# A change to a kernel

A Trainium2 kernel in Tile. Each change is traced through the code before it is run; then its result is given, and at the end why.

## The inputs

From the reference program:

~~~python
D_MODEL = 1024
BATCH = 1
SEQ = 1024
DEPTH = 2
MIX_WIDTH = D_MODEL
ATTN_WIDTH = MIX_WIDTH // 2
POOL_WIDTH = MIX_WIDTH - ATTN_WIDTH
HEAD_DIM = 64
N_HEADS = ATTN_WIDTH // HEAD_DIM
N_KV_HEADS = 2
GROUP = N_HEADS // N_KV_HEADS
KV_WIDTH = N_KV_HEADS * HEAD_DIM
WINDOW = 128
BLOCK = 128
ROT_DIM = HEAD_DIM // 4
ROPE_THETA = 500000.0
POOL_WINDOWS = (2, 4, 8, 16)
N_POOL_GROUPS = len(POOL_WINDOWS)
POOL_GROUP_WIDTH = POOL_WIDTH // N_POOL_GROUPS
IN_WIDTH = ATTN_WIDTH + 2 * KV_WIDTH + POOL_WIDTH
D_FF = ((int(np.ceil(8 * D_MODEL / 3)) + 255) // 256) * 256
N_MOD = 6
EPS = 1e-6
NEG_INF = -1e30
kernel_name = "hybrid_swa_sink_pool_swiglu_block"
_drawn_inputs = setup_inputs
def setup_inputs(seed: int = 0) -> dict:
    key = jax.random.key(seed)
    ks = jax.random.split(key, 20)
    f32 = jnp.float32
    def nrm(k, shape, scale):
        return jax.random.normal(k, shape, f32) * scale
    x = jax.random.normal(ks[0], (BATCH, SEQ, D_MODEL), f32)
    c = jax.random.normal(ks[1], (BATCH, D_MODEL), f32)
    offsets = jax.random.randint(ks[2], (BATCH, 1), 0, 4096, dtype=jnp.int32)
    positions = (offsets + jnp.arange(SEQ, dtype=jnp.int32)[None, :]).astype(jnp.int32)
    return {
        "x": x,
        "c": c,
        "positions": positions,
        "ada_w": nrm(ks[3], (DEPTH, D_MODEL, N_MOD * D_MODEL), D_MODEL ** -0.5),
        "ada_b": nrm(ks[4], (DEPTH, N_MOD * D_MODEL), 0.02),
        "w_in": nrm(ks[5], (DEPTH, D_MODEL, IN_WIDTH), D_MODEL ** -0.5),
        "b_in": nrm(ks[6], (DEPTH, IN_WIDTH), 0.02),
        "sinks": nrm(ks[7], (DEPTH, N_HEADS), 1.0),
        "pool_w": nrm(ks[8], (DEPTH, N_POOL_GROUPS, POOL_GROUP_WIDTH, POOL_GROUP_WIDTH), POOL_GROUP_WIDTH ** -0.5),
        "pool_scale": 1.0 + nrm(ks[9], (DEPTH, POOL_WIDTH), 0.1),
        "w_out": nrm(ks[10], (DEPTH, MIX_WIDTH, D_MODEL), MIX_WIDTH ** -0.5),
        "w_gate": nrm(ks[11], (DEPTH, D_MODEL, D_FF), D_MODEL ** -0.5),
        "w_up": nrm(ks[12], (DEPTH, D_MODEL, D_FF), D_MODEL ** -0.5),
        "w_down": nrm(ks[13], (DEPTH, D_FF, D_MODEL), D_FF ** -0.5),
        "g_pre_mix": 1.0 + nrm(ks[14], (DEPTH, D_MODEL), 0.02),
        "g_post_mix": 1.0 + nrm(ks[15], (DEPTH, D_MODEL), 0.02),
        "g_pre_ffn": 1.0 + nrm(ks[16], (DEPTH, D_MODEL), 0.02),
        "g_post_ffn": 1.0 + nrm(ks[17], (DEPTH, D_MODEL), 0.02),
    }
def setup_inputs(seed=0):
    import zlib
    import numpy as np
    out = dict(_drawn_inputs(seed))
    spreads = {}
    factors = {'b_in': 4.744,
     'sinks': 8.0,
     'g_pre_mix': 4.015,
     'g_post_mix': 3.755,
     'g_pre_ffn': 3.639,
     'g_post_ffn': 4.664}
    for name, (base, spread) in spreads.items():
        noise = np.random.default_rng([zlib.crc32(name.encode()), seed]).standard_normal(out[name].shape)
        drawn = base * np.exp(spread * noise) if base else spread * noise
        out[name] = __import__('jax').numpy.asarray(drawn.astype(out[name].dtype))
    for name, factor in factors.items():
        out[name] = (out[name] * factor).astype(out[name].dtype)
    return out
~~~

## The kernel

This version passes the check below. Parts that the changes do not touch are left out, as marked.

~~~python
import math
from contextlib import ExitStack
import numpy as np
import concourse.bass as bass
import concourse.tile as tile
from concourse import mybir
from concourse.masks import make_identity
from concourse._compat import with_exitstack
F32 = mybir.dt.float32
F32R = mybir.dt.float32r
BF16 = mybir.dt.bfloat16
I32 = mybir.dt.int32
# ... lines 13 to 16 left out
P = 128
S = 1024
D = 1024
DEPTH = 2
NH = 8
NKV = 2
GRP = NH // NKV
HD = 64
ATT = NH * HD
KVW = NKV * HD
QK = ATT + KVW
QKV = ATT + 2 * KVW
# ... lines 29 to 33 left out
KD = D // P
T = 512
NT = T // P
# ... lines 37 to 42 stand in the diff
ROT = HD // 4
RH = ROT // 2
# ... lines 45 to 49 left out
    parts, rest = [], 2.0 * math.pi
    for _ in range(6):
        step = 2.0 ** (math.floor(math.log2(rest)) - 5)
        part = math.floor(rest / step) * step
# ... lines 54 to 80 left out
):
    nc = tc.nc
    const = ctx.enter_context(tc.tile_pool(name="const", bufs=1))
    small = ctx.enter_context(tc.tile_pool(name="small", bufs=1))
    sb = ctx.enter_context(tc.tile_pool(name="sb", bufs=1))
    ps = ctx.enter_context(tc.tile_pool(name="ps", bufs=1, space=PSUM))
    dr = ctx.enter_context(tc.tile_pool(name="dr", bufs=1, space=DRAM))
    SMALL = dict(junk=1, st=9, rs=8, ss=4, halo=8, rows=1, cols=2, colp=4, sk=2)
    SHARED = dict(hT=8, fn=4, raw=2, hi=3, lo=3, sa=2, sb=2, ar=2, ada=1, ph=3, G=1)
# ... lines 90 to 95 left out
    def region(name):
        if "pool" in now:
            now.pop("pool").release()
        if name:
            now.update(name=name, pool=tc.alloc_tile_pool(name=name, bufs=1, reuse_waits="tile"))
    def t_(tag, shape, dt=F32):
        if tag in SMALL:
            return small.tile(shape, dt, tag=tag, name=tag, bufs=SMALL[tag])
        if tag in SHARED:
            return sb.tile(shape, dt, tag=tag, name=tag, bufs=SHARED[tag])
        return now["pool"].tile(shape, dt, tag=tag, name=tag, bufs=REGIONS[now["name"]][tag])
    WIDE = dict(raw=2048, hi=1024, lo=1024)
    def part(tag, n=512):
        tile_, used = now.get(tag, (None, WIDE[tag]))
        if used + n > WIDE[tag]:
            tile_, used = t_(tag, [P, WIDE[tag]], F32 if tag == "raw" else F32R), 0
        now[tag] = (tile_, used + n)
        return tile_[:, used : used + n]
    region("mix")
    def acc_bank():
        return ps.tile([P, 512], F32, tag="acc", name="acc", bufs=4)
# ... lines 117 to 126 left out
    c_act = const.tile([P, KD], F32, name="c_act")
    ident_r = const.tile([P, P], F32R, name="ident")
    ident_made = nc.vector.tensor_copy(ident_r, eye)
    ident = ident_r.bitcast(F32)
# ... lines 131 to 166 left out
        for part in two_pi_parts():
# ... lines 168 to 181 left out
    recent = {}
    def split(hi, lo, src):
        a = nc.scalar.activation(hi, src, AF.Copy)
        v = nc.vector.tensor_sub(lo, src, hi.bitcast(F32))
        for ins, prev in zip((a, v), recent.get("hold", ())):
            after(ins, prev)
        recent["cast"], recent["split"] = a, v
    def weight(*srcs):
        raw = part("raw")
        for psl, view, src in srcs:
# ... lines 192 to 195 left out
        hi, lo = part("hi"), part("lo")
        split(hi, lo, raw)
        return hi, lo
    def after(ins, prev):
        tc.add_manual_dep(
            ins.ins, prev.ins.name,
            mybir.DependencyInfo(mybir.DependencyClass.NoSync, mybir.DependencyReason.DATA),
            reason="order on the same engine",
        )
    def one_ahead(makers):
        makers = iter(makers)
        held = [next(makers)()]
        def ask():
            now_ = held.pop()
            for make in makers:
                held.append(make())
                break
            return now_
# ... lines 214 to 225 stand in the diff
        z = t_("rs", [P, 8])[:, :n]
        nc.vector.tensor_scalar(a, ss, 1.0 / D, EPS, op0=ALU.mult, op1=ALU.add)
# ... lines 228 to 230 left out
        for _ in range(3):
# ... lines 232 to 236 left out
    def ada_sum(l, n0, got, whole=False):
        src = ada_w[l].rearrange("(p j) n -> p j n", j=KD)
        acc, ws = None, []
# ... lines 240 to 262 left out
    NROW = 6 * KD + 2 * KD + 4 + 4
# ... lines 264 to 266 left out
        for src, n in (
            (ada_b[l], 6 * KD), (g_pre_mix[l], KD), (g_pre_ffn[l], KD),
            (pool_scale[l], 4), (b_in[l, QKV:INW], 4),
        ):
# ... lines 271 to 274 left out
        bank = msc_bank()
        nc.tensor.transpose(bank[:, :NROW], rows, ident[:NROW, :NROW])
        cols = t_("cols", [P, NROW])
        nc.vector.tensor_copy(cols, bank[:, :NROW])
        return cols
    FIRST_BLOCKS = (
# ... lines 281 to 284 left out
        k0, nk, tags, step = FIRST_BLOCKS[b]
        cw = nk * P
        src = ada_w[0].rearrange("(p j) n -> p j n", j=KD)
        nj = KD // len(tags)
        ws = []
# ... lines 290 to 310 left out
        bank = msc_bank()[0:1, : ws[0].shape[1]]
# ... lines 312 to 318 left out
        bank = msc_bank()
# ... lines 320 to 324 left out
        for m, part in enumerate((1, 0)):
# ... lines 326 to 334 left out
    def ada_pair(l, sub, cols, ab):
        held = {}
        def close(r, hi, lo):
# ... lines 338 to 349 stand in the diff
            tv = bank[:, 0:16].rearrange("p (i m o) -> p m o i", i=4, m=2)
            for m in range(2):
# ... lines 352 to 361 left out
    def ada_columns(l, sub, cols, ab):
        def close(r, acc):
            bank = msc_bank()
            for i in range(4):
                nc.tensor.matmul(
                    bank[:, i : i + 1], acc[:, i * P : (i + 1) * P], ones[:, 0:1], start=True, stop=True
                )
            m, o = r // 2, slice(r % 2 * 4, r % 2 * 4 + 4)
            k0 = (3 * sub + 1 - m) * KD
            nc.vector.tensor_add(ab[:, m, o], bank[:, 0:4], cols[:, k0 + o.start : k0 + o.stop])
            if m == 0:
                ada_scale(ab, sub, o, cols)
        return [
            (l, (3 * sub + 1 - r // 2) * D + r % 2 * 512, lambda acc, r=r: close(r, acc), True)
# ... lines 376 to 381 stand in the diff
            n0 = (3 * sub + 2) * D + half * 512
            o = slice(half * 512, half * 512 + 512)
            gb = t_("ar", [P, 512])[0:1]
            gg = t_("ar", [P, 512])[0:1]
            nc.sync.dma_start(gb, ada_b[l : l + 1, n0 : n0 + 512])
            nc.sync.dma_start(gg, (g_post_ffn if sub else g_post_mix)[l : l + 1, o])
            bank = msc_bank()
            nc.tensor.matmul(bank[0:1, :], picks[:, 3:4], hi, start=True, stop=False)
            nc.tensor.matmul(bank[0:1, :], picks[:, 3:4], lo, start=False, stop=True)
            nc.vector.tensor_add(gb, bank[0:1, :], gb)
            nc.vector.tensor_mul(gb, gb, gg)
            nc.sync.dma_start(row[:, o], gb)
        return [
            (l, (3 * sub + 2) * D + half * 512, lambda hi, lo, half=half: close(half, hi, lo))
            for half in range(2)
        ]
    def load_gate(l, sub):
        G = t_("G", [P, D])
# ... lines 400 to 410 stand in the diff
    def square_sum(ss, t, i, src):
        junk = t_("junk", [P, 512], BF16)
        recent["square"] = nc.scalar.activation(
            junk, src, AF.Square, accum_out=ss[:, 2 * t + i : 2 * t + i + 1]
        )
# ... lines 416 to 423 left out
        ins = nc.vector.tensor_tensor_reduce(
            out=junk, in0=src, in1=src, scale=1.0, scalar=0.0, op0=ALU.mult, op1=ALU.add,
            accum_out=ss[:, 2 * t + i : 2 * t + i + 1],
        )
        after(ins, ident_made)
    def stats(xs, ss, ts=range(NT), junk=None):
# ... lines 430 to 437 left out
    def normalise(xs, rstd, into=None, cs=slice(0, D), hold=None):
        xs = [xt[:, cs] for xt in xs]
# ... lines 440 to 448 left out
    def pre_norm_raw(k, ab, prev, xs, hf=None, bank=None):
# ... lines 450 to 452 left out
        scale, shift = ab[:, 0, k : k + 1], ab[:, 1, k : k + 1]
        nc.scalar.activation(hf, bank, AF.Identity, bias=shift, scale=scale)
        return hf
    def transposed(k, prev, xs):
# ... lines 457 to 463 stand in the diff
    def pre_norm_piece(k, ab, prev, xs, keep=None, hf=None, bank=None):
        hf = pre_norm_raw(k, ab, prev, xs, hf, bank)
        if keep is not None:
            nc.sync.dma_start(keep, hf)
        both = t_("hT", [P, 2 * T], F32R)
        hi, lo = both[:, 0:T], both[:, T : 2 * T]
# ... lines 470 to 472 left out
        xs = []
        for _ in range(NT // 2):
# ... lines 475 to 478 left out
        xs = wide_tiles(tag)
# ... lines 480 to 482 left out
    def post_norm(h, fn, ss, xs):
        rstd = inv_rms(ss)
        yield
        new = dr.tile([T, D], F32, tag=f"x{h}", name=f"x{h}", bufs=2)
        sq = t_("rs", [P, 8])
        for t in range(NT):
            for i in range(2):
                cs = slice(i * 512, (i + 1) * 512)
                nc.vector.scalar_tensor_tensor(
                    fn[t][:, cs], fn[t][:, cs], rstd[:, t : t + 1], xs[t][:, cs], op0=ALU.mult, op1=ALU.add
                )
                square_sum(sq, t, i, fn[t][:, cs])
            nc.sync.dma_start(new[t * P : (t + 1) * P, :], fn[t])
            yield
        spill[h] = new
        normalise(fn, inv_rms(sq))
        yield
    def scaled_add(fn, rstd, G, xt):
        nc.vector.scalar_tensor_tensor(fn, fn, rstd, G, op0=ALU.mult, op1=ALU.mult)
        nc.vector.tensor_add(fn, fn, xt)
    def post_ffn(h, fn, ss, G, into=None):
# ... lines 504 to 528 left out
    def finish(h, t, fn, ss, G, xt=None, ahead=None):
        rstd = inv_rms(ss[:, 2 * t : 2 * t + 2]) if xt is None else inv_rms_ahead(ss[:, 2 * t : 2 * t + 1], ahead)
        rows = slice(t * P, (t + 1) * P)
        for i in range(2):
            cs = slice(i * 512, (i + 1) * 512)
            if xt is None:
                x_ = t_("ar", [P, 512])
                nc.sync.dma_start(x_, spill[h][rows, cs])
                scaled_add(fn[t][:, cs], rstd, G[:, cs], x_)
            else:
                nc.vector.scalar_tensor_tensor(
                    fn[t][:, cs], fn[t][:, cs], rstd, xt[:, cs], op0=ALU.mult, op1=ALU.add
                )
            nc.sync.dma_start(out[0, h * T + rows.start : h * T + rows.stop, cs], fn[t][:, cs])
    def natural_proj(fn, left, wsrc, ss, G):
        K = len(left)
        lows = {}
        for nh in range(2):
            cs = slice(nh * 512, (nh + 1) * 512)
            banks = [acc_bank() for _ in range(NT)]
            for k in range(K):
                wh, wl = weight(*wsrc(k, nh))
                lh = part("hi")
                if k in lows:
                    ll = lows[k]
                    nc.scalar.activation(lh, left[k], AF.Copy)
                else:
                    if nh == 0 and k < 6:
                        lows[k] = t_("uT" if k < 4 else "pt", [P, UW], F32R)[:, :T]
                    ll = lows[k] if k in lows else part("lo")
# ... lines 559 to 568 stand in the diff
        for _ in stream:
            i += 1
            for o in others:
                while o[2] * steps < o[1] * i:
                    o[2] += 1
                    next(o[0], None)
    def drain(stream):
        for _ in stream:
            pass
# ... lines 578 to 580 left out
    attn = {}
# ... lines 582 to 585 left out
    def q_rows(l, k):
        return weight((ALLP, None, w_in[l, k * P : (k + 1) * P, 0:ATT]))
    def u_rows(l, k):
# ... lines 589 to 595 stand in the diff
            if k % 2 == 0:
                wh, wl = ask()
            cs = slice(k % 2 * 256, k % 2 * 256 + 256)
            hi, lo = hT[k]
            for t in range(NT):
                first, second = t % 2 == 0, t % 2 == 1
                other = mm3(
                    dsts[t], hi[:, tiles[t]], lo[:, tiles[t]], wh[:, cs], wl[:, cs],
# ... lines 604 to 635 stand in the diff
            if h == 0:
                nc.gpsimd.memset(ut[:, 0:HALO], 0.0)
                halo = t_("halo", [P, HALO])
                nc.gpsimd.tensor_copy(halo, ut[:, T : T + HALO])
                halos[g] = halo
# ... lines 641 to 646 stand in the diff
        nr = NH + NKV
        cb, sbc = (
            tab[:, blk : blk + 1, :].rearrange("p b (o d) -> p b o d", o=2).to_broadcast([P, nr, 2, RH])
            for tab in (cos_t, sin_t)
        )
        tmp = room[:, : 2 * nr * RH].rearrange("p (n o d) -> p n o d", n=nr, o=2)
# ... lines 653 to 678 stand in the diff
        bv = bank.rearrange("p (n o k) -> p (n o) k", n=NKV, o=2)
        if blk == 0:
            attn["k", 0] = t_("sa", [P, NKV * 2, 2 * P], F32R)
        nc.scalar.activation(attn["k", blk][:, :, P : 2 * P], bv, AF.Copy)
        if blk + 1 < NB:
            nxt = t_("sa", [P, NKV * 2, 2 * P], F32R)
            nc.scalar.activation(nxt[:, :, 0:P], bv, AF.Copy)
            attn["k", blk + 1] = nxt
    def att_queries(n, qkv):
        stk = part("hi").rearrange("p (i o d) -> p i o d", i=GRP, o=2)
# ... lines 689 to 697 stand in the diff
        qT = t_("qT", [P, GRP * P], F32R)
        nc.scalar.activation(qT, bank, AF.Copy)
        return qT
    def att_seen(blk):
        return slice(0 if blk else P, 2 * P)
    def att_scores(blk, u, qT, kT, S):
        bank = msc_bank()
        cs = att_seen(blk)
# ... lines 706 to 713 stand in the diff
            nc.scalar.activation(dst, both[:, :, 0, :], AF.Copy)
        else:
            nc.gpsimd.memset(dst, NEG)
        seen = own.bitcast(I32).rearrange("p (o k) -> p o k", o=1).to_broadcast([P, 2, P])
        nc.vector.copy_predicated(dst, seen, both[:, :, 1, :])
    def att_max(S):
        mx = t_("st", [P, 8])[:, :GRP]
# ... lines 721 to 727 stand in the diff
            nc.scalar.activation(
# ... lines 729 to 741 stand in the diff
        if not blk:
            for v in views:
# ... lines 744 to 760 left out
    def att_values(blk, n, probs, cat, t):
# ... lines 762 to 764 left out
        for ck in (1, 0) if blk else (1,):
# ... lines 766 to 773 left out
            if opening:
                attn["open"] = ins
        if n == NKV - 1:
            nc.scalar.activation(
# ... lines 778 to 824 stand in the diff
        nc.sync.dma_start(raw.rearrange("p (g d) -> p g d", g=4), pool_w[l].rearrange("g c d -> c g d"))
        pwh, pwl = (t_(tag, [P, 512], F32R) for tag in ("pwh", "pwl"))
        split(pwh, pwl, raw)
        def mapped(g, hi, lo_):
            bank = msc_bank()
            sl = slice(g * P, (g + 1) * P)
# ... lines 831 to 833 left out
        late = None
        for g, w in enumerate(WINDOWS):
# ... lines 836 to 838 left out
            while width < w:
# ... lines 840 to 842 left out
                cur = nxt
# ... lines 844 to 848 left out
            if h == 0:
# ... lines 850 to 863 stand in the diff
        def wsrc(i, nh):
            k = order[i]
            cs = slice(nh * 512, (nh + 1) * 512)
            if k < GRP:
                return (
                    (slice(0, HD), None, w_out[l, k * HD : (k + 1) * HD, cs]),
                    (slice(HD, P), None, w_out[l, (GRP + k) * HD : (GRP + k + 1) * HD, cs]),
                )
            return ((ALLP, None, w_out[l, k * P : (k + 1) * P, cs]),)
        fn = [t_("fn", [P, D]) for _ in range(NT)]
        ss = t_("ss", [P, 8])
        return fn, ss, natural_proj(fn, left, wsrc, ss, G)
    HK = KD // 2
    B11, B12, B21, B22, T1, T2, T3, T4 = "b11", "b12", "b21", "b22", "t1", "t2", "t3", "t4"
    LEFTS = ("a11", "a12", "a22", "s1", "s2", "s3", "s4")
    def up_right():
# ... lines 880 to 898 left out
    def double(hi, lo, right):
        banks = [acc_bank() for _ in range(2)]
        for m, bank in enumerate(banks):
            for k in range(HK):
                sl = slice((m * HK + k) * P, (m * HK + k + 1) * P)
                mm3(bank, hi[:, sl], lo[:, sl], *right[k], k == 0, k == HK - 1)
        return banks
    def up_rows(w, l, kh, c0, c1):
        return w[l, kh * HK * P : (kh + 1) * HK * P, c0 * P : c1 * P].rearrange("(a p) n -> p a n", p=P)
    def halves_of(pair):
        return pair[:, 0:512], pair[:, 512:1024]
# ... lines 910 to 916 stand in the diff
            for half, w in zip(halves_of(raw), (w_gate, w_up)):
                nc.sync.dma_start(half.rearrange("p (a b) -> p a b", b=P), up_rows(w, l, kh, 2 * p, 2 * p + 1))
# ... lines 919 to 922 left out
        for i, (p, kh) in enumerate(jobs):
# ... lines 924 to 931 stand in the diff
                    nc.scalar.activation(xm, bank, AF.Copy)
# ... lines 933 to 943 left out
        for kh in range(2):
# ... lines 945 to 975 left out
        bank = times(a11, T2)
# ... lines 977 to 980 left out
        bank = times(a11, T3)
        added(U, bank, X)
        yield
        bank = times(a21, T1)
# ... lines 985 to 989 left out
        bank = times(a12, B22)
# ... lines 991 to 999 left out
        bank = times(a22, T4)
# ... lines 1001 to 1006 left out
    DOWN_GROUPS = [(0, 1)] + [(p, p + 2) for p in range(1, NPAIR, 2)]
# ... lines 1008 to 1010 left out
        def load(name, g):
            odd, dh = int(name[1]) - 1, int(name[2]) - 1
            p0, p1 = DOWN_GROUPS[g]
            tag = "hT" if name == B11 else ("one_" if p1 == 1 else "two_") + name
            w = t_(tag, [P, p1 - p0, 512])
            wd[name].append(w)
            return nc.sync.dma_start(w, rows[odd][:, p0:p1, dh * 512 : (dh + 1) * 512])
# ... lines 1018 to 1020 left out
        raw, lh, ll = (
            part(tag, 2 * w).rearrange("p (i n) -> p i n", n=w)[:, :n, :] for tag in ("raw", "hi", "lo")
        )
# ... lines 1024 to 1027 left out
        left = left_of(kept["a11"], *DOWN_GROUPS[0], 0, T)
# ... lines 1029 to 1059 left out
        jobs = [
            ("p1", "a11", b11.__getitem__, e1), ("p2", "a12", b21.__getitem__, e2),
            ("p5", "s1", combine(b12, b12, b11), e5), ("p6", "s2", combine(b12, b22, b12), e6),
            ("p3", "s4", b22.__getitem__, e3), ("p7", "s3", combine(b22, b12, b11), e7),
            ("p4", "a22", None, e4),
        ]
        right4 = combine(b21, b21, b12)
        def products(name, g, lh, ll, rights, banks, ts, evict, t0=None):
# ... lines 1068 to 1104 left out
        name, a, _, evict = jobs[-1]
# ... lines 1106 to 1128 left out
        return dict(cols=cols_of(rows or load_col_rows(l)), abm=t_("colp", [P, 2, KD]), abf=t_("colp", [P, 2, KD]))
    def layer_rows(l, d):
        bq = t_("bqkv", [P, QKV])
# ... lines 1132 to 1139 left out
    xs = x0
# ... lines 1141 to 1143 left out
    par = layer_cols(0, rows0)
    acc = ada_first_row(wss[0])
# ... lines 1146 to 1154 left out
        bank = transposed(k0, None, xs)
# ... lines 1156 to 1162 left out
    acc = ada_first_row(wss[1])
    recent["hold"] = recent["cast"], recent["split"]
    rest = []
# ... lines 1166 to 1170 left out
    normalise(xs, rstd, cs=FIRST_COLS[1], hold=recent["hold"])
# ... lines 1172 to 1174 left out
    for b in range(NB0):
# ... lines 1176 to 1200 left out
            first_pieces(b + 1)
        if (k0 + nk) % 2 == 0:
# ... lines 1203 to 1210 stand in the diff
        if l:
            layer_rows(l, par)
        pieces = {}
        def piece_read(k, ins):
            pieces[k] = pre_norm_piece(k, par["abm"], ins, xs1)
        qkvs = {h: [] for h in range(NHALF)}
        uts = {h: [] for h in range(NHALF)}
        cats = {}
        qkvs[0] = [t_("qkv", [P, QKV]) for _ in range(NT)] if l else qkvs0
        def dense0():
            yield from q_pass(l, hts[0], par, qkvs[0], ask) if l else queries0
            yield from kv_pass(l, hts[0], par, qkvs[0], ask) if l else keys0
        ask = one_ahead(
# ... lines 1224 to 1283 stand in the diff
            ops.update(up_right())
            for k in range(HK):
                f0, f1 = (
                    pre_norm_raw(kk, par["abf"], None, fn, part_)
                    for kk, part_ in zip((k, k + HK), halves_of(t_("sa", [P, 2 * T])))
                )
# ... lines 1290 to 1296 stand in the diff
            nxt = layer_cols(l + 1)
            jobs = ada_columns(l + 1, 0, nxt["cols"], nxt["abm"])
        side = ada_stream(ada_gate(l, 1))
        wd, load = down_loads(l)
# ... lines 1301 to 1308 left out
        drain(side)
        G = load_gate(l, 1)
        side = ada_stream(jobs)
        prelude = down_prelude(wd, kept)
        region("down")
        fn = [[t_(tag, [P, D]) for _ in range(NT)] for tag in ("fn",)]
        fn.append([t_(tag, [P, D]) for tag in ("sa", "sa", "sb", "sb")])
        ss = [t_("ss", [P, 8]) for _ in range(NHALF)]
# ... lines 1317 to 1356 left out
        if nxt:
            region("mix")
            xs1 = wide_tiles("cfb")
            drain(post_ffn(1, fn[1], ss[1], G, xs1))
# ... lines 1361 to 1376 left out
    for i, (shape, dtype) in enumerate(_OUTS):
# ... lines 1378 to 1388 left out
~~~

## The check

Each version is built for the chip and then run in the instruction-level simulator with its race detector on. The run must end, and the outputs must be finite and agree with the reference within bounds. A version can fail by a data race, a semaphore race, a deadlock, NaN or inf, wrong values, a read of memory that it has not written, or a refusal by the build. The simulator fills memory that was never written with NaN and refuses most reads of bytes that still belong to an earlier tile. Tile gives a tile its slot at its first write; tiles of one tag take their slots in the order in which the code first writes them, while other ready work may be reordered; a deadlock over slots is found when the kernel is built.

## Change 1, to the kernel above

~~~diff
--- before.py
+++ after.py
@@ -37,6 +37,7 @@
 NHALF = S // T
 WINDOWS = (2, 4, 8, 16)
 HALO = 16
+STEP = 12 * T
 UW = 576
 EPS = 1e-6
 THETA = 500000.0
@@ -214,12 +215,50 @@
         return ask
     ALLP = slice(0, P)
     tiles = [slice(t * P, (t + 1) * P) for t in range(NT)]
+    issued = [0.0]
+    DONE = float("inf")
+    def mm(dst, lhs, rhs, start, stop):
+        issued[0] += math.prod(dst.shape[1:])
+        return nc.tensor.matmul(dst, lhs, rhs, start=start, stop=stop)
+    def turn(dst, src, eye_):
+        issued[0] += 2 * math.prod(dst.shape[1:])
+        return nc.tensor.transpose(dst, src, eye_)
     def mm3(dst, lh, ll, rh, rl, first, last, prev=None):
-        ins = nc.tensor.matmul(dst, lh, rh, start=first, stop=False)
+        ins = mm(dst, lh, rh, first, False)
         if prev is not None:
             after(ins, prev)
-        nc.tensor.matmul(dst, lh, rl, start=False, stop=False)
-        return nc.tensor.matmul(dst, ll, rh, start=False, stop=last)
+        mm(dst, lh, rl, False, False)
+        return mm(dst, ll, rh, False, last)
+    class Chain:
+        def __init__(self, steps, begin=0.0):
+            self.steps, self.due = steps, issued[0] + begin * STEP
+        def step(self):
+            gap = next(self.steps, None)
+            self.due = DONE if gap is None else issued[0] + gap * STEP
+    class Chains:
+        def __init__(self, steps, begin, period):
+            self.rest, self.live = list(steps), []
+            self.begin, self.period = issued[0] + begin * STEP, period
+        @property
+        def due(self):
+            return min([c.due for c in self.live] + [self.begin if self.rest else DONE])
+        def step(self):
+            if self.rest and self.due == self.begin:
+                self.live.append(Chain(self.rest.pop(0)))
+                self.begin = max(self.begin, issued[0]) + self.period * STEP
+            else:
+                min(self.live, key=lambda c: c.due).step()
+                self.live = [c for c in self.live if c.due < DONE]
+    def weave(main, *sides):
+        for _ in main:
+            while sides:
+                first = min(sides, key=lambda c: c.due)
+                if first.due > issued[0]:
+                    break
+                first.step()
+    def finish_off(*sides):
+        while (first := min(sides, key=lambda c: c.due)).due < DONE:
+            first.step()
     def rsqrt_mean(ss, n):
         a = t_("rs", [P, 8])[:, :n]
         y = t_("rs", [P, 8])[:, :n]
@@ -338,12 +377,13 @@
             if r == 0:
                 held["bank"] = msc_bank()
             dst, pick = held["bank"][0:4, :], picks[:, 3 - r : 7 - r]
-            nc.tensor.matmul(dst, pick, hi, start=r == 0, stop=False)
-            nc.tensor.matmul(dst, pick, lo, start=False, stop=r == 3)
+            mm(dst, pick, hi, r == 0, False)
+            mm(dst, pick, lo, False, r == 3)
             if r < 3:
                 return
             rows = t_("ar", [P, 512])[0:4]
             nc.scalar.activation(rows, dst, AF.Copy)
+            yield 0.5
             bank = msc_bank()
             for i in range(4):
                 nc.tensor.transpose(bank[:, 4 * i : 4 * i + 4], rows[:, i * P : (i + 1) * P], ident[0:4, 0:4])
@@ -376,6 +416,8 @@
             for r in range(4)
         ]
     gates = {}
+    later = []
+    pace = {"pool": 2.0}
     def ada_gate(l, sub):
         gates[l, sub] = row = dr.tile([1, D], F32, tag="gate", name="gate", bufs=2 * DEPTH)
         def close(half, hi, lo):
@@ -400,11 +442,39 @@
         nc.sync.dma_start(G, gates[l, sub].to_broadcast([P, D]))
         return G
     ADA = KD // 2 + 1
+    def ada_flow(jobs, ring, gap):
+        ws = [(l, n0, j) for l, n0, _ in jobs for j in range(KD)]
+        def load(i):
+            if i < len(ws):
+                l, n0, j = ws[i]
+                src = ada_w[l].rearrange("(p j) n -> p j n", j=KD)
+                nc.sync.dma_start(ring[i % len(ring)], src[:, j, n0 : n0 + 512])
+        for i in range(len(ring)):
+            load(i)
+        yield gap
+        for q, (_, _, close) in enumerate(jobs):
+            acc = t_("ada", [P, 512])
+            for j in range(KD):
+                i, c_ = q * KD + j, c_act[:, j : j + 1]
+                w = ring[i % len(ring)]
+                if j == 0:
+                    ins = nc.vector.tensor_scalar(acc, w, c_, None, op0=ALU.mult)
+                else:
+                    ins = nc.vector.scalar_tensor_tensor(acc, w, c_, acc, op0=ALU.mult, op1=ALU.add)
+                after(ins, recent["split"])
+                load(i + len(ring))
+                if j % 2:
+                    yield gap
+            got = [t_("ph", [P, 512], F32R) for _ in range(2)]
+            split(*got, acc)
+            yield CLOSE
+            yield from close(*got) or ()
+    CLOSE = 1.5
     def ada_stream(jobs):
         for l, n0, close, *whole in jobs:
             got = []
             yield from ada_sum(l, n0, got, *whole)
-            close(*got)
+            yield from close(*got) or ()
     spill = {}
     for h in range(NHALF):
         spill[h] = x[0, h * T : (h + 1) * T, :]
@@ -457,7 +527,7 @@
         src = [xt[:, k * P : (k + 1) * P] for xt in xs]
         bank = msc_bank()
         for t in range(NT):
-            ins = nc.tensor.transpose(bank[:, t * P : (t + 1) * P], src[t], ident)
+            ins = turn(bank[:, t * P : (t + 1) * P], src[t], ident)
             if prev is not None:
                 after(ins, prev)
         return bank
@@ -559,10 +629,10 @@
                     split(lh, ll, left[k])
                 for t in range(NT):
                     mm3(banks[t], lh[:, tiles[t]], ll[:, tiles[t]], wh, wl, k == 0, k == K - 1)
-                yield
-            for t in range(NT):
-                square_sum(ss, t, nh, banks[t])
-                nc.vector.tensor_mul(fn[t][:, cs], banks[t], G[:, cs])
+                    if k == K - 1:
+                        square_sum(ss, t, nh, banks[t])
+                        nc.vector.tensor_mul(fn[t][:, cs], banks[t], G[:, cs])
+                    yield
     def run(stream, steps=0, *others):
         others = [[o, n, 0] for o, n in others]
         i = 0
@@ -589,7 +659,7 @@
         return weight((ALLP, None, w_in[l, k * P : (k + 1) * P, QKV:INW]))
     def all_rows(rows, l, step=1):
         return [lambda k=k: rows(l, k) for k in range(0, KD, step)]
-    def kv_pass(l, hT, par, qkvs, ask, pairs=None):
+    def kv_pass(l, hT, par, qkvs, ask, pairs=None, fine=False):
         banks = pairs or [acc_bank() for _ in range(2)]
         dsts = [banks[t // 2][:, t % 2 * 256 : t % 2 * 256 + 256] for t in range(NT)]
         for k in range(KD):
@@ -604,32 +674,59 @@
                     k == 0 and not second, k == KD - 1 and not first,
                     other if second and k in (0, KD - 1) else None,
                 )
-            if k % 2 == 1:
+                if fine:
+                    yield
+            if k % 2 == 1 and not fine:
                 yield
         for t in range(NT):
             nc.vector.tensor_add(qkvs[t][:, ATT:QKV], dsts[t], par["bq"][:, ATT:QKV])
-    def q_pass(l, hT, par, qkvs, ask, first=None):
+    def q_pass(l, hT, par, qkvs, ask, first=None, fine=False):
         banks = [acc_bank() for _ in range(NT)]
+        ends = []
         for k in range(KD):
             wh, wl = ask()
+            if fine and k >= KD - 2:
+                ends.append((wh, wl))
+                continue
             hi, lo = hT[k]
             for t in range(NT):
                 mm3(banks[t], hi[:, tiles[t]], lo[:, tiles[t]], wh, wl, k == 0, k == KD - 1)
                 if first and k == 0 and t == 1:
                     first()
+                if fine:
+                    yield
+            if k and later:
+                later.pop(0)()
+            if not fine:
+                yield
+        if not fine:
+            for t in range(NT):
+                nc.vector.tensor_add(qkvs[t][:, 0:ATT], banks[t], par["bq"][:, 0:ATT])
+            return
+        for t in range(NT):
+            for k, (wh, wl) in zip((KD - 2, KD - 1), ends):
+                hi, lo = hT[k]
+                mm3(banks[t], hi[:, tiles[t]], lo[:, tiles[t]], wh, wl, False, k == KD - 1)
+            nc.vector.tensor_add(qkvs[t][:, 0:ATT], banks[t], par["bq"][:, 0:ATT])
             yield
-        for t in range(NT):
-            nc.vector.tensor_add(qkvs[t][:, 0:ATT], banks[t], par["bq"][:, 0:ATT])
     def u_pass(l, h, hT, cols, uts, piece_read, ask):
         banks = [acc_bank() for _ in range(4)]
+        ends = []
         for k in range(KD):
             wh, wl = ask()
+            if k >= KD - 2:
+                ends.append((k, wh, wl))
+                continue
             for g in range(4):
                 sl = slice(g * P, (g + 1) * P)
-                ins = mm3(banks[g], wh[:, sl], wl[:, sl], *hT[k], k == 0, k == KD - 1)
+                ins = mm3(banks[g], wh[:, sl], wl[:, sl], *hT[k], k == 0, False)
+                yield
             piece_read(k, ins)
             yield
         for g in range(4):
+            sl = slice(g * P, (g + 1) * P)
+            for k, wh, wl in ends:
+                ins = mm3(banks[g], wh[:, sl], wl[:, sl], *hT[k], False, k == KD - 1)
             ut = t_("uT", [P, UW])[:, : HALO + T]
             c0 = 6 * KD + 2 * KD + 4 + g
             nc.scalar.activation(ut[:, HALO:], banks[g], AF.Identity, bias=cols[:, c0 : c0 + 1])
@@ -641,6 +738,8 @@
             else:
                 nc.gpsimd.tensor_copy(ut[:, 0:HALO], halos[g])
             uts.append(ut)
+            yield
+        later.extend(lambda k=k: piece_read(k, ins) for k, _, _ in ends)
     def att_rotary(blk, qkv, room):
         rot = qkv[:, 0:QK].rearrange("p (n d) -> p n d", d=HD)
         both = rot[:, :, 0:ROT].rearrange("p n (o d) -> p n o d", o=2)
@@ -653,26 +752,28 @@
         nc.vector.tensor_mul(tmp, both[:, :, ::-1, :], sbc)
         nc.vector.tensor_mul(both, both, cb)
         nc.vector.tensor_add(both, both, tmp)
-    def att_keys(blk, qkv):
+    def att_vals(blk, qkv):
         vh = t_("vz", [P, 3, HD], F32R)
         vl = t_("vz", [P, 3, HD], F32R)
         for v in (vh, vl):
             nc.gpsimd.tensor_copy(v[:, 1, :], vz_zero)
         vsrc = qkv[:, QK:QKV].rearrange("p (n d) -> p n d", d=HD)
-        for n in range(NKV):
-            nc.scalar.activation(vh[:, 2 * n, :], vsrc[:, n, :], AF.Copy)
-            nc.vector.tensor_sub(vl[:, 2 * n, :], vsrc[:, n, :], vh[:, 2 * n, :].bitcast(F32))
+        nc.scalar.activation(vh[:, 0:3:2, :], vsrc, AF.Copy)
+        nc.vector.tensor_sub(vl[:, 0:3:2, :], vsrc, vh[:, 0:3:2, :].bitcast(F32))
         attn["v", blk] = (vh, vl)
+    def att_keys(blk, qkv):
         stk = part("hi").rearrange("p (n o d) -> p n o d", n=NKV, o=4)
         hi, lo = stk[:, :, 0:4:3, :], stk[:, :, 1:3, :]
         ksrc = qkv[:, ATT:QK].rearrange("p (n o d) -> p n o d", n=NKV, o=1).to_broadcast([P, NKV, 2, HD])
         nc.scalar.activation(hi, ksrc, AF.Copy)
         nc.vector.tensor_sub(lo, ksrc, hi.bitcast(F32))
+        return stk
+    def att_keys_turned(blk, stk):
         bank = msc_bank()
         for n in range(NKV):
             for o in range(2):
                 i = 2 * n + o
-                nc.tensor.transpose(
+                turn(
                     bank[:, i * P : (i + 1) * P].bitcast(F32R),
                     stk[:, n, 2 * o : 2 * o + 2].rearrange("p a d -> p (a d)"), ident_r,
                 )
@@ -689,9 +790,11 @@
         qsrc = qkv[:, n * GRP * HD : (n + 1) * GRP * HD].rearrange("p (i d) -> p i d", d=HD)
         nc.scalar.activation(stk[:, :, 0, :], qsrc, AF.Copy)
         nc.vector.tensor_sub(stk[:, :, 1, :], qsrc, stk[:, :, 0, :].bitcast(F32))
+        return stk
+    def att_queries_turned(stk):
         bank = msc_bank()
         for i in range(GRP):
-            nc.tensor.transpose(
+            turn(
                 bank[:, i * P : (i + 1) * P].bitcast(F32R),
                 stk[:, i].rearrange("p a d -> p (a d)"), ident_r,
             )
@@ -706,8 +809,8 @@
         for ii in range(2):
             dst = bank[:, ii * 2 * P : (ii + 1) * 2 * P][:, cs]
             q = qT[:, (2 * u + ii) * P : (2 * u + ii + 1) * P]
-            nc.tensor.matmul(dst, q, kT[0][:, cs], start=True, stop=False)
-            nc.tensor.matmul(dst, q, kT[1][:, cs], start=False, stop=True)
+            mm(dst, q, kT[0][:, cs], True, False)
+            mm(dst, q, kT[1][:, cs], False, True)
         both = bank.rearrange("p (i o k) -> p i o k", i=2, o=2)
         dst = S[:, 2 * u : 2 * u + 2, 0:P]
         if blk:
@@ -721,7 +824,7 @@
         nc.vector.tensor_reduce(mx, S, axis=mybir.AxisListType.X, op=ALU.max)
         nc.vector.tensor_scalar(mx, mx, -SCALE, None, op0=ALU.mult)
         return mx
-    def att_softmax(S, nm):
+    def att_softmax(S, nm, on_act):
         sm = t_("st", [P, 8])[:, :GRP]
         es = t_("st", [P, 8])[:, :GRP]
         for i in range(GRP):
@@ -729,13 +832,19 @@
                 S[:, i, :], S[:, i, :], AF.Exp, bias=nm[:, i : i + 1], scale=SCALE, accum_out=sm[:, i : i + 1]
             )
         nc.vector.reciprocal(es, sm)
+        if on_act:
+            nc.scalar.activation(S[:, 0, 0:P], S[:, 0, 0:P], AF.Copy, scale=es[:, 0:1])
+            nc.scalar.activation(S[:, 1, 0:P], S[:, 1, 0:P], AF.Copy, scale=es[:, 1:2])
+        rest = slice(2 if on_act else 0, GRP)
+        n = rest.stop - rest.start
         nc.vector.tensor_mul(
-            S[:, :, 0:P], S[:, :, 0:P], es.rearrange("p (i o) -> p i o", o=1).to_broadcast([P, GRP, P])
+            S[:, rest, 0:P], S[:, rest, 0:P],
+            es[:, rest].rearrange("p (i o) -> p i o", o=1).to_broadcast([P, n, P]),
         )
     def att_probs(blk, S):
         bank = msc_bank()
         for i in range(GRP):
-            nc.tensor.transpose(bank[:, i * P : (i + 1) * P], S[:, i, 0:P], ident)
+            turn(bank[:, i * P : (i + 1) * P], S[:, i, 0:P], ident)
         seen = [t_("pth", [P, 512], F32R) for _ in range(2)]
         split(*seen, bank)
         views = [r.rearrange("p (i q) -> p i q", i=GRP) for r in seen]
@@ -778,47 +887,41 @@
                 cat[:, :, t * P : (t + 1) * P], pv.rearrange("p (j q) -> p j q", j=GRP), AF.Copy
             )
     ATT_STEPS = NT * NKV * 4 + 3
-    def attention(h, qkvs, sink, cat):
-        NG = NT * NKV
-        prev, late = None, []
-        def flush():
-            while late:
-                att_values(*late.pop(0))
-        for g in range(NG + 1):
-            cur = None
-            if g < NG:
-                t, n = divmod(g, NKV)
-                blk = h * NT + t
-                both = t_("sb", [P, D])
-                S = both[:, : GRP * (P + 1)].rearrange("p (i k) -> p i k", i=GRP)
-                room = both[:, GRP * (P + 1) :]
-                if n == 0:
-                    if t == 0:
-                        att_rotary(blk, qkvs[t], room)
-                    att_keys(blk, qkvs[t])
-                    if t + 1 < NT:
-                        att_rotary(blk + 1, qkvs[t + 1], room)
-                qT = att_queries(n, qkvs[t])
-                hs = slice(n * GRP, (n + 1) * GRP)
-                nc.gpsimd.tensor_copy(S[:, :, P : P + 1], sink[:, hs].rearrange("p (i o) -> p i o", o=1))
-                yield
-            flush()
-            if prev:
-                att_softmax(prev[3], prev[4])
-                yield
+    def attention(h, qkvs, sink, cat, begin, period):
+        def group(t, n):
+            blk = h * NT + t
+            both = t_("sb", [P, D])
+            S = both[:, : GRP * (P + 1)].rearrange("p (i k) -> p i k", i=GRP)
+            room = both[:, GRP * (P + 1) :]
+            keys = None
+            if n == 0:
+                if t == 0:
+                    att_rotary(blk, qkvs[t], room)
+                keys = att_keys(blk, qkvs[t])
+            queries = att_queries(n, qkvs[t])
+            if n == 0 and t + 1 < NT:
+                att_rotary(blk + 1, qkvs[t + 1], room)
+            hs = slice(n * GRP, (n + 1) * GRP)
+            nc.gpsimd.tensor_copy(S[:, :, P : P + 1], sink[:, hs].rearrange("p (i o) -> p i o", o=1))
+            yield LEADS[0]
+            if keys is not None:
+                att_keys_turned(blk, keys)
+            qT = att_queries_turned(queries)
+            yield LEADS[1]
+            kT = attn["k", blk]
             for u in range(GRP // 2):
-                if cur is None and g < NG:
-                    cur = (blk, n, t, S)
-                if cur:
-                    kT = attn["k", blk]
-                    att_scores(blk, u, qT, (kT[:, 2 * n], kT[:, 2 * n + 1]), S)
-                    if u:
-                        cur = (*cur, att_max(S))
-                if prev and u == 0:
-                    late.append((prev[0], prev[1], att_probs(prev[0], prev[3]), cat, prev[2]))
-                yield
-            prev = cur
-        flush()
+                att_scores(blk, u, qT, (kT[:, 2 * n], kT[:, 2 * n + 1]), S)
+                if u == 0:
+                    yield LEADS[2]
+            att_softmax(S, att_max(S), h == 0)
+            yield LEADS[3]
+            probs = att_probs(blk, S)
+            if n == 0:
+                att_vals(blk, qkvs[t])
+            yield LEADS[4]
+            att_values(blk, n, probs, cat, t)
+        return Chains([group(t, n) for t in range(NT) for n in range(NKV)], begin, period)
+    LEADS = (0.8, 0.8, 0.25, 3.2, 2.2)
     POOL_STEPS = len(WINDOWS) + 1
     def pool_mix(l, h, uts, cols, cat):
         raw = part("raw")
@@ -850,14 +953,13 @@
                 head = pooled[:, 0:HALO]
                 nc.vector.tensor_mul(head, cur[:, HALO : 2 * HALO], rcnt[:, g, :])
                 nc.vector.tensor_sub(head, head, u[:, HALO : 2 * HALO])
-            hi, lo_ = part("hi"), part("lo")
+            hi, lo_ = t_("uT", [P, UW], F32R)[:, :T], part("lo")
             split(hi, lo_, pooled)
             if late:
                 mapped(*late)
             late = (g, hi, lo_)
-            yield
+            yield pace["pool"]
         mapped(*late)
-        yield
     def mix_out(l, cats, G):
         order = [*range(GRP, KD), *range(GRP)]
         left = [cats[k // 4][:, k % 4, :] for k in order]
@@ -910,7 +1012,7 @@
     def gated(dst, g, u):
         nc.scalar.activation(g, g, AF.Silu)
         nc.vector.tensor_mul(dst, g, u)
-    def up_firsts(l, pairs, ops, kept, xs):
+    def up_firsts(l, pairs, ops, kept, xs, room=None):
         jobs = [(p, kh) for p in pairs for kh in range(2)]
         def operand(p, kh):
             raw, hi, lo = part("raw", 1024), part("hi", 1024), part("lo", 1024)
@@ -924,8 +1026,17 @@
             left = nxt
             if i + 1 < len(jobs):
                 nxt = operand(*jobs[i + 1])
-            banks = double(*left, ops[(B11, B21)[kh]])
-            if kh == 0:
+            banks = [acc_bank() for _ in range(2)]
+            for m, bank in enumerate(banks):
+                for k in range(HK):
+                    sl = slice((m * HK + k) * P, (m * HK + k + 1) * P)
+                    mm3(bank, left[0][:, sl], left[1][:, sl], *ops[(B11, B21)[kh]][k], k == 0, k == HK - 1)
+                    if k < HK - 1 or m == 0:
+                        yield
+            if kh == 0 and room:
+                xc = t_(room, [P, 2, D])
+                x, c = xc[:, 0, :], xc[:, 1, :]
+            elif kh == 0:
                 x, c = t_("sa", [P, 1024]), t_("sb", [P, 1024])
             for bank, xm, cm in zip(banks, halves_of(x), halves_of(c)):
                 if kh == 0:
@@ -1203,8 +1314,6 @@
             next(keys0)
     normalise(xs1, rstd1)
     rotary_tables(recent["cast"])
-    def ada_jobs(l):
-        return ada_stream(ada_gate(l, 0) + ada_pair(l, 1, par["cols"], par["abf"]))
     FIRST = (3, NPAIR - 3)
     for l in range(DEPTH):
         cols = par["cols"]
@@ -1224,60 +1333,73 @@
             (all_rows(q_rows, l) + all_rows(kv_rows, l, 2) if l else [])
             + all_rows(u_rows, l) + all_rows(q_rows, l) + all_rows(kv_rows, l, 2)
         )
-        side = ada_jobs(l)
+        side = iter(())
         run(dense0(), 12 if l else 4, (side, 2 if l else 1))
         cats[0] = (t_("cfa", [P, 4, T]), t_("cfa", [P, 4, T]))
         qkvs[1] = [t_("qkv", [P, QKV]) for _ in range(NT)]
-        att = attention(0, qkvs[0], par["sink"], cats[0][0])
+        by_hand = tc.manual_schedule(engines={mybir.EngineType.PE})
+        by_hand.__enter__()
+        def gate_flow():
+            one, two = ada_gate(l, 0)
+            yield from ada_flow([one], [cats[0][1][:, i, :] for i in range(4)], 1.3)
+            while 1 not in cats:
+                yield 0.5
+            yield from ada_flow([two], [cats[1][1][:, i, :] for i in range(4)], 1.3)
+        gate = Chain(gate_flow())
+        att = attention(0, qkvs[0], par["sink"], cats[0][0], 0.5, 3.8)
         def dense():
             yield from u_pass(l, 0, hts[0], cols, uts[0], piece_read, ask)
-            yield from q_pass(l, pieces, par, qkvs[1], ask)
-            yield from kv_pass(l, pieces, par, qkvs[1], ask)
-        def pool0():
-            for _ in range(KD):
-                yield
-            yield from pool_mix(l, 0, uts[0], cols, cats[0][1])
-        run(dense(), 2 * KD + 4, (att, ATT_STEPS + 2), (pool0(), KD + POOL_STEPS), (side, 16))
-        drain(att)
-        cats[1] = (t_("cfb", [P, 4, T]), t_("cfb", [P, 4, T]))
+            pool.due = issued[0] + 1.5 * STEP
+            cats[1] = (t_("cfb", [P, 4, T]), t_("cfb", [P, 4, T]))
+            yield from q_pass(l, pieces, par, qkvs[1], ask, None, True)
+            yield from kv_pass(l, pieces, par, qkvs[1], ask, None, True)
+        pool = Chain(pool_mix(l, 0, uts[0], cols, cats[0][1]), DONE)
+        weave(dense(), att, pool, gate)
+        finish_off(pool, gate)
         G = load_gate(l, 0)
         fn, ss, out0 = mix_out(l, cats[0], G)
-        att = attention(1, qkvs[1], par["sink"], cats[1][0])
-        run(out0, 2 * KD, (side, 4 * ADA), (att, 16))
-        drain(side)
+        late = att
+        att = attention(1, qkvs[1], par["sink"], cats[1][0], 14.0, 4.2)
+        ring = [cats[1][1][:, i, :] for i in range(4)]
+        pair = Chain(ada_flow(ada_pair(l, 1, par["cols"], par["abf"]), ring, 0.8))
+        weave(out0, late, att, pair)
+        finish_off(late)
         res0 = load_residual(0)
         kept0 = dr.tile([KD, P, T], F32, tag="h0", name="h0", bufs=DEPTH)
         hts0 = []
         def first_half():
-            yield from post_norm(0, fn, ss, res0)
+            for _ in post_norm(0, fn, ss, res0):
+                yield 0.5
+            while pair.due < DONE:
+                yield 0.5
+            yield 1.0
             for k in range(KD):
                 hts0.append(pre_norm_piece(k, par["abf"], None, fn, kept0[k]))
                 if k == KD - 3:
                     next(firsts[0])
-                yield
+                yield 0.5
         ops = {}
         kept = {
             n: dr.tile([P, NPAIR, 512], F32, tag=f"keep{n}", name=f"keep{n}", bufs=DEPTH) for n in LEFTS
         }
         firsts_x = dr.tile([sum(FIRST), P, 1024], F32, tag="firsts", name="firsts", bufs=DEPTH)
         firsts = [
-            up_firsts(l, pairs, ops, kept, firsts_x)
-            for pairs in (range(FIRST[0]), range(FIRST[0], sum(FIRST)))
+            up_firsts(l, pairs, ops, kept, firsts_x, room)
+            for pairs, room in ((range(FIRST[0]), "cfa"), (range(FIRST[0], sum(FIRST)), None))
         ]
-        pre = first_half()
+        pre = Chain(first_half())
         ask1 = one_ahead(all_rows(u_rows, l))
-        run(u_pass(l, 1, pieces, cols, uts[1], lambda k, ins: None, ask1), KD, (att, 10), (pre, NT + 2 + KD))
-        pool = pool_mix(l, 1, uts[1], cols, cats[1][1])
-        drain(pre)
+        weave(u_pass(l, 1, pieces, cols, uts[1], lambda k, ins: None, ask1), att, pair, pre)
+        pool = Chain(pool_mix(l, 1, uts[1], cols, cats[1][1]), 1.5)
+        finish_off(pair, pre)
         ops.update({B11: hts0[:HK], B21: hts0[HK:]})
-        run(firsts[0], 2 * FIRST[0], (att, ATT_STEPS), (pool, POOL_STEPS))
-        drain(att)
-        drain(pool)
+        weave(firsts[0], att, pool)
+        finish_off(pool)
         xs = load_residual(1)
         fn, ss, out1 = mix_out(l, cats[1], G)
-        for i, _ in enumerate(out1, 1):
-            if i == 2 * KD:
-                next(firsts[1])
+        weave(out1, att)
+        next(firsts[1])
+        by_hand.__exit__(None, None, None)
         def second_norm():
             yield from post_norm(1, fn, ss, xs)
             region("up")
@@ -1290,7 +1412,7 @@
                 up_sums(k, f0, f1, kept0, ops)
                 yield
         norm = second_norm()
-        run(firsts[1], 2 * FIRST[1], (norm, NT + 2 + HK + 2))
+        run(firsts[1], 16 * FIRST[1], (norm, NT + 2 + HK + 2))
         drain(norm)
         nxt, jobs = None, []
         if l + 1 < DEPTH:
~~~

### Trace

**Step 1. The hunks in order.**
- `STEP = 12 * T` = 6144 is a new unit of columns issued.
- `mm`, `turn` and `mm3` count `issued[0]`. `Chain`, `Chains`, `weave` and `finish_off` decide emission order from that count.
- `ada_pair`'s `close` becomes a generator. `later` and `pace` are new. `ada_flow` uses a caller's ring of four [P,512] slices, tags `ada` and `ph`.
- `natural_proj` yields per `t` and evacuates each bank early.
- `kv_pass`, `q_pass` and `u_pass` get finer yields. The last two k of q and u are done bank by bank, and two pieces go through `later`.
- Attention is split into `group` generators. `att_vals` uses the stepped slice 0:3:2. `att_softmax` puts part of its work on ScalarE.
- `pool_mix` takes `hi` from tag `uT`.
- `up_firsts` inlines `double` and may use a `cfa` tile.
- The driver replaces `run`/`drain` by `weave` under a hand order on PE, and loses `drain(att)` before each `mix_out`.

**Step 2. `later`.** Do pieces 6 and 7 exist before `hT[6]` is read? `later.pop(0)()` runs in `q_pass` at k=1 and k=2; `hi, lo = hT[k]` for 6 and 7 is in the final loop. The default `k=k` binds each index. The two no-ops left by the second `u_pass` are popped in the next layer's first `q_pass`. Nothing is missing.

**Step 3. PSUM flags.** In `u_pass` the opening matmul has `k == 0` and the closing one `k == KD - 1` in `ends`. `q_pass` matches it. Each bank holds one accumulation group; the PSUM page of the Trainium skill lets the flagless matmuls add after the first one clears the bits. Sound.

**Step 4. `uT` for `hi` in the pool.** Group g's `u` is last read in forming `pooled`, and `split(hi, lo_, pooled)` follows, so its slot can return. The bufs count is in left-out lines. No fault shows.

**Step 5. `hT` in `first_half`.** `hts0[k]` comes every 0.5 step, while `u_pass` frees `pieces[k]` about one per step and 6, 7 only at the end. Could PE block? `pre_norm_raw` copies the bank to `hf` first, so a late `hT` slot holds `hf`, not at once a bank; the depth of `hf` is in left-out lines. Open, not shown to fail.

**Step 6. Who writes `cats[0][0]` before `out0` reads it?** Previously `drain(att)` stood before `mix_out`. Now `finish_off(pool, gate)` leaves `att` out; `late = att` runs inside `weave(out0, late, att, pair)`, and `finish_off(late)` comes after. In `mix_out`, `order = [*range(GRP, KD), *range(GRP)]`, so index 4 has `left[4] = cats[0][0][:, 0, :]`, all 512 columns. `natural_proj` reads it by `split(lh, ll, left[k])` after only 16 yields of nh=0. Nothing but the count holds that read back, so the count has to be run.

**Step 7. The count, in units of 256 columns (STEP = 24).** An `mm3` of 512 is 6 and a piece is 4. A group costs: turned 8 (n=0) or 4, scores 4+4, probs 4. The lines of `att_values` are left out; the largest plausible count is three 512-column products for each of two `ck`, which is 12. Block 0 is halved in scores and values. Gaps are 19.2, 19.2, 6, 76.8, 52.8; the period is 91.2 and the beginning 12.
- First trips: main yields 6, 12; group 0 starts at 12. Group 1 has due 103.2 and starts at the yield at 108.
- Middle: group 2 starts at 204, during `u_pass`'s ends; `u_pass` ends at 258. Group 3 starts at 296, group 4 at 392, group 5 at 484, with the pool's four mappings counted at 6 each.
- `q_pass` ends at 568 (572 after a group step). `kv_pass` gives 32 yields of 3. Group 6 starts at 578 and group 7 at 670.
- Group 7's turned step is at 691. `dense` ends at 704.

**Step 8. Into `out0`.** Group 7 continues:
- first score at 710 to 726, due 732;
- second score and softmax at 736 to 740, due 816.8;
- `out0` trip k=0 ends at 752, k=1 at 776, k=2 at 812 (with group 6's values at 788);
- in k=3 the yield at 818 runs `att_probs`, leaving 822 and due 874.8; k=3 ends at 840.

At 840 `out0` resumes with index 4 and emits the read of `cats[0][0]`. Group 7's `att_values` is due at 874.8, 35 units later. It carries t=3, n=1, and `if n == NKV - 1` is what makes the activation into `cat[:, :, t * P : (t + 1) * P]`. Columns 384 to 511 therefore have no writer in the code before that read.

**Step 9. Can the unseen values count save it?** If the values are counted lower, `dense` ends earlier against a fixed period, and the read moves further ahead of the write. A larger count than three products per block has no source in the printed shapes. Could Tile hold the read? Its dependencies follow accesses already traced; a write emitted later becomes a write after the read. So the read goes first on every schedule.

**Step 10. The other places.** `weave(out1, att)` has the same shape without even a later `finish_off(att)`; it rests on the same count. `up_firsts` with `room="cfa"` runs after `out0`, so `cats[0]` is done by then. In `att_softmax`, `es[:, 0:1]` is a [P,1] scale, legal on ScalarE, written by `reciprocal` before. `att_vals` runs before the group's `att_values`, and block order keeps `attn["v", blk - 1]` written earlier. Gate rings: `cats[0][1]` is used before the pool writes it, and `cats[1][1]` exists once `dense` makes it.

**Step 11. Weighing.** The certain fault is the premature read of the last 128 columns of the attention half in `out0`, in layer 0. Those bytes are unwritten in this tile, or still an earlier tile's. The slot questions of steps 4 and 5 are only possible. The forecast is an unwritten read; the remaining doubt is the left-out matmuls and the closeness of the count, about one and a half steps.

Verdict before the run: it reads memory that it has not written, or goes out of bounds (chance of passing: 24 in 100).

### Result

The version read memory that it had not written, or went out of bounds.

~~~text
RuntimeError: Attempt to read data for sbuf tensor cfa_714 (id: 112) accessed memory that's potentially conflicting with
  - cfa_421 (line 107, id: 75)
~~~

## Trying a fix

Steps 6 to 8 found it. `cfa_714` is likely `cats[0][0]`, whose columns 384 to 511 `out0` reads before group 7 writes them; `cfa_421`, made at line 107, is the bytes' earlier tile. Step 10's `weave(out1, att)` has the same shape, so both are mended.

~~~diff
--- before.py
+++ after.py
@@ -1363,6 +1363,7 @@
         ring = [cats[1][1][:, i, :] for i in range(4)]
         pair = Chain(ada_flow(ada_pair(l, 1, par["cols"], par["abf"]), ring, 0.8))
-        weave(out0, late, att, pair)
+        weave((next(out0) for _ in range(NT * GRP)), late, att, pair)
         finish_off(late)
+        weave(out0, att, pair)
         res0 = load_residual(0)
         kept0 = dr.tile([KD, P, T], F32, tag="h0", name="h0", bufs=DEPTH)
@@ -1398,5 +1399,7 @@
         xs = load_residual(1)
         fn, ss, out1 = mix_out(l, cats[1], G)
-        weave(out1, att)
+        weave((next(out1) for _ in range(NT * GRP)), att)
+        finish_off(att)
+        drain(out1)
         next(firsts[1])
         by_hand.__exit__(None, None, None)
~~~

Sixteen yields cover exactly the four pooled rows of `order`; attention then finishes before index 4 is read, whatever the count, and the overlap up to there stays. The new risk is a slot cycle from emitting the last steps back to back in the fixed PE order, or a second early read hidden behind the first. The build already accepted nearly the same order, so a pass is more likely than not. Chance of passing: 66 in 100.

The patched version passed the check.

The pass bears out the missing order in `out0`. The patch cures it: the last writes are emitted ahead of the read by code. It gives up pacing attention steps still pending after sixteen yields. The `out1` hunk mends the sibling, but no run tested it alone, so a fault there is not proven. The layer stays unshown, and the patched version was not run on a chip. No further place shows the slip.

## Why change 1 failed

Tile takes dependencies from accesses already traced, so a read emitted before its writer does not wait for that writer. Before the change, `drain(att)` stood ahead of `mix_out` and emitted every attention write first. A chip would be harmed too, since the projection would take stale bytes (not run).

The trace in hindsight. Steps 6 to 8 decided it: the lost drain, index 4, and the last group's late write.

Step 7's end of `dense` at 704 holds: from its own 572, the 96 units of `kv_pass` plus 36 of group work (12 for group 4, 4 for group 5, 16 for group 6, 4 for group 7) give 704. Group 5's values fall due at 707.8 and follow inside `out0` at 710, which gives step 8's 726, 752 and 840, so the gap before the write stands.

The counts of `att_values` and of the pool mapping rest on left-out lines; step 9 covers a lower count for the values. The runs bear out the early read, though not each number of the count. Step 10's sibling in `out1` is closed in the patched version, without a run that shows it failing. Step 4's `uT` use and step 5's piece order both stay unchanged there, and the version passes, so neither doubt became a failure in this check.

To carry over. When a drain before a consumer is replaced by pacing on an issue count, find the consumer's first read of each produced tile and check that the producer's last write is emitted before it. A line of code makes that sure; an order that rests on the count alone has to be counted out, and counted again after each change.
